# A change to a kernel

A Trainium2 kernel in raw Bass. Each change is traced through the code before it is run; then its result is given, and at the end why.

## The inputs

From the reference program:

~~~python
D_MODEL = 1024
BATCH = 1
SEQ = 512
DEPTH = 1
GDN_HEADS = 4
GDN_HEAD_DIM = 128
GDN_WIDTH = GDN_HEADS * GDN_HEAD_DIM
CONV_WIDTH = 4
CHUNK = 64
SWA_HEADS = 8
SWA_HEAD_DIM = 64
SWA_WIDTH = SWA_HEADS * SWA_HEAD_DIM
DILATED_CONFIGS = ((128, 1), (512, 4), (2048, 16))
BAND_BLOCK = 128
MIX_WIDTH = GDN_WIDTH + SWA_WIDTH
IN_SIZES = (3 * GDN_WIDTH, GDN_WIDTH, GDN_HEADS, GDN_HEADS, SWA_WIDTH, SWA_WIDTH, SWA_WIDTH)
IN_COLS = sum(IN_SIZES)
IN_SPLITS = tuple(int(c) for c in np.cumsum(IN_SIZES)[:-1])
D_FF = 2816
FFN_CONV_WIDTH = 3
RMS_EPS = 1e-6
L2_EPS = 1e-6
SSM_GROUP = 16
SSM_STATE = 64
SSM_WIDTH = D_MODEL // 2
SSM_GROUPS = SSM_WIDTH // SSM_GROUP
HEAD_DIM = 64
N_HEADS = D_MODEL // HEAD_DIM
N_KV = N_HEADS // 4
HPG = N_HEADS // N_KV
ATTN_WIDTH = N_HEADS * HEAD_DIM
KV_WIDTH = N_KV * HEAD_DIM
CMP_BLOCK = 32
CMP_STRIDE = 16
CMP_HIDDEN = 4 * HEAD_DIM
SLC_BLOCK = 64
SLC_TOPK = 16
WINDOW = 512
Q_CHUNK = 64
FORCED_SCORE = 1e4
N_GROUPS = 4
EPS = 1e-6
def setup_inputs(seed=0):
    out = dict(first_inputs(seed))
    for name, value in second_inputs(seed + 1).items():
        if name != "x":
            out[name + "_2"] = value
    return out
def setup_inputs(seed=0):
    import zlib
    import numpy as np
    out = dict(_drawn_inputs(seed))
    spreads = {}
    factors = {'ln1': 2.932,
     'gdn_norm': 5.278,
     'ln2': 3.687,
     'ada_b_2': 3.891,
     'norm1_g_2': 8.0,
     'ssm_lam_re_2': 8.0,
     'ssm_lam_im_2': 5.3,
     'ssm_log_dt_2': 5.835,
     'ssm_b_re_2': 7.019,
     'ssm_b_im_2': 7.405,
     'ssm_c_re_2': 8.0,
     'ssm_c_im_2': 7.351,
     'nsa_cmp_pos_2': 8.0,
     'norm2_g_2': 3.656,
     'moe_b_group_2': 8.0,
     'moe_b_expert_2': 8.0,
     'final_g_2': 2.786}
    for name, (base, spread) in spreads.items():
        noise = np.random.default_rng([zlib.crc32(name.encode()), seed]).standard_normal(out[name].shape)
        drawn = base * np.exp(spread * noise) if base else spread * noise
        out[name] = __import__('jax').numpy.asarray(drawn.astype(out[name].dtype))
    for name, factor in factors.items():
        out[name] = (out[name] * factor).astype(out[name].dtype)
    return out
~~~

## The kernel

This version passes the check below. Parts that the changes do not touch are left out, as marked.

~~~python
import math
from contextlib import ExitStack
import numpy as np
import concourse.bass as bass
from concourse import mybir
F32 = mybir.dt.float32
ALU = mybir.AluOpType
ACT = mybir.ActivationFunctionType
AX = mybir.AxisListType.X
NEG = -1e30
U32 = mybir.dt.uint32
NSLOT = 4
NEXP = 32
NDYN = 7
NBLK = NEXP + NDYN
SKIP = 8192.0
SLOT = 4096
ARENA = 52900
def layout(items):
    at, n = {}, 0
    for name, *shape in items:
        w = int(np.prod(shape))
        at[name] = (n, shape)
        n += w
    return at, n
CONST_ITEMS = [("ident", 128), ("ones", 128), ("triU", 128), ("blk", 128), ("m1", 128), ("mb", 5, 128),
               ("ndist", 512), ("lnc", 512), ("cb", 512), ("cmpm", 4, 32), ("valid", 4), ("iota32", 32),
               ("iota16", 16), ("iota", 128), ("triS", 128), ("tokv", 2, 8), ("pid", 1)]
COLS_ITEMS = [("ln1", 8), ("ln2", 8), ("n1", 8), ("n2", 8), ("cqkv", 4, 12), ("gdn", 1), ("fconv", 3, 22),
# ... lines 30 to 32 left out
CONST_AT, CONST_N = layout(CONST_ITEMS)
COLS_AT, COLS_N = layout(COLS_ITEMS)
def shape_constants():
# ... lines 36 to 38 left out
    def level(b):
        row, col = i[None, :], i[:, None]
        return (row // (2 * b) == col // (2 * b)) & (row // b % 2 == 1) & (col // b % 2 == 0)
# ... lines 42 to 44 left out
    dist = 128 * off + i[:, None] - np.tile(i, 4)[None, :]
# ... lines 46 to 54 left out
    c["iota32"] = np.tile(np.arange(32), (128, 1))
    c["iota16"] = np.tile(np.arange(16), (128, 1))
    c["iota"] = np.tile(i, (128, 1))
# ... lines 58 to 62 left out
class Engine:
    def __init__(self, e, sem):
        self.e, self.sem, self.n, self.seen, self.load = e, sem, 0, {}, 0.0
    def wait(self, *toks):
        for t in toks:
            if t is None:
                continue
            if isinstance(t, list):
                self.wait(*t)
                continue
            sem, v = t
            if v > self.seen.get(sem.name, 0):
                self.e.wait_ge(sem, v)
                self.seen[sem.name] = v
    def mark(self, ins):
        ins.then_inc(self.sem, 1)
        self.n += 1
        return (self.sem, self.n)
    def last(self):
        return (self.sem, self.n) if self.n else None
    def __call__(self, fn, *toks):
        self.wait(*toks, self.last())
        return self.mark(fn(self.e))
def program(nc, I, out, dbg=None, stop=None):
    ctx = ExitStack()
    def sem(name):
        return ctx.enter_context(nc.semaphore(name))
    with ctx:
        M = ctx.enter_context(nc.sbuf_tensor("arena", [128, ARENA], F32))
        PS = ctx.enter_context(nc.psum_tensor("banks", [128, 8, 512], F32))
        V = Engine(nc.vector, sem("s_v"))
        A = Engine(nc.scalar, sem("s_a"))
        G = Engine(nc.gpsimd, sem("s_g"))
        PE = Engine(nc.tensor, sem("s_pe"))
        SY = Engine(nc.sync, sem("s_sy"))
        compute = [V, A, G, PE]
        xs_d = nc.dram_tensor("xs_rows", (512, 1024), F32, kind="Internal").ap()
        y_d = nc.dram_tensor("y_rows", (1024, 1024), F32, kind="Internal").ap()
        top = [0]
        def alloc(*shape):
            n = int(np.prod(shape))
            o = top[0]
            top[0] += n
            assert top[0] <= ARENA, top[0]
            return view(o, *shape)
        def view(o, *shape):
            n = int(np.prod(shape))
            ap = M[:, o:o + n]
            if len(shape) == 2:
                ap = ap.rearrange("p (a b) -> p a b", a=shape[0])
            elif len(shape) == 3:
                ap = ap.rearrange("p (a b c) -> p a b c", a=shape[0], b=shape[1])
            return ap
        def bc(ap, *shape):
            return ap.to_broadcast([128, *shape])
        bank_free = [[] for _ in range(8)]
        bank_held = [False] * 8
        bank_at = [0]
        def take():
            for _ in range(8):
                b = bank_at[0]
                bank_at[0] = (b + 1) % 8
                if not bank_held[b]:
                    bank_held[b] = True
                    PE.wait(bank_free[b])
                    return b, PS[:, b, :]
            raise RuntimeError("banks")
        def give(b, *toks):
            bank_held[b] = False
            bank_free[b] = list(toks)
        ring = [view(alloc_o, SLOT) for alloc_o in range(0, NSLOT * SLOT, SLOT)]
        top[0] = NSLOT * SLOT
# ... lines 135 to 137 left out
        ring_at = [0]
        def stream(src):
            s = next(x % NSLOT for x in range(ring_at[0], ring_at[0] + NSLOT) if ring_free[x % NSLOT] is not None)
            ring_at[0] = (s + 1) % NSLOT
            SY.wait(ring_free[s])
            ring_free[s] = None
            n = src.shape[-1]
            nc.sync.dma_start(ring[s][:, 0:n], src).then_inc(ring_sem[s], 16)
            ring_n[s] += 16
            return s, ring[s], (ring_sem[s], ring_n[s])
        def stream_rows(rows, offset, done, *toks):
            s = next(x % NSLOT for x in range(ring_at[0], ring_at[0] + NSLOT) if ring_free[x % NSLOT] is not None)
            ring_at[0] = (s + 1) % NSLOT
            G.wait(ring_free[s], *toks)
            ring_free[s] = None
            nc.gpsimd.indirect_dma_start(out=ring[s], out_offset=None, in_=rows, in_offset=offset).then_inc(done, 16)
            return s, ring[s]
        def unload(s, tok):
            ring_free[s] = [tok]
        def reserve(slots, *engines):
            for s in slots:
                for e in engines:
                    e.wait(ring_free[s])
                ring_free[s] = None
            return slots[0] * SLOT
        def give_back(slots, *toks):
            for s in slots:
                ring_free[s] = list(toks)
        dma_n = [0]
        def fetch(dst, src, *toks):
            s = sem(f"s_d{dma_n[0]}")
            dma_n[0] += 1
            A.wait(*toks)
            nc.scalar.dma_start(dst, src).then_inc(s, 16)
            return (s, 16)
        stores = []
        def store(dst, src, *toks):
            s = sem(f"s_o{len(stores)}")
            SY.wait(*toks)
            nc.sync.dma_start(dst, src).then_inc(s, 16)
            stores.append((s, 16))
        def fence():
            toks = [e.last() for e in compute]
            for e in compute:
                e.wait(*toks)
        def dump(name, ap, *toks):
            if dbg is not None and name in dbg:
                if len(ap.shape) == 3:
                    ap = ap.rearrange("p a b -> p (a b)")
                store(dbg[name], ap, *toks, *[e.last() for e in compute])
                for e in compute:
                    e.wait(stores[-1])
        def pick(cost_v, cost_a):
            if V.load + cost_v <= A.load + cost_a:
                V.load += cost_v
                return V
            A.load += cost_a
            return A
        def evac(dst, src, *toks, scale=None, bias=None, eng=None):
            n = int(np.prod(src.shape[1:]))
            e = eng or pick(n / 0.96 + 130, n / 1.2 + 190)
            if e is A:
                if bias is not None:
                    return A(lambda e: e.activation(dst, src, ACT.Identity, bias=bias,
                                                    scale=1.0 if scale is None else scale), *toks)
                return A(lambda e: e.activation(dst, src, ACT.Copy, scale=1.0 if scale is None else scale), *toks)
            if scale is None and bias is None:
                return V(lambda e: e.tensor_copy(dst, src), *toks)
            if bias is None:
                return V(lambda e: e.tensor_scalar(dst, src, scale, None, ALU.mult), *toks)
            return V(lambda e: e.tensor_scalar(dst, src, scale, bias, ALU.mult, ALU.add), *toks)
        def group(o, pairs):
            n = len(pairs)
            for k, (l, r) in enumerate(pairs):
                ins = nc.tensor.matmul(o, l, r, start=(k == 0), stop=(k == n - 1))
            return ins
        def tp(o, i, rows=128):
            return nc.tensor.transpose(o, i, ident[0:rows, 0:rows])
        cst = alloc(CONST_N)
        col = alloc(COLS_N)
        def part(base, at, name):
            o, shape = at[name]
            ap = base[:, o:o + int(np.prod(shape))]
            if len(shape) == 2:
                ap = ap.rearrange("p (a b) -> p a b", a=shape[0])
            if len(shape) == 3:
                ap = ap.rearrange("p (a b c) -> p a b c", a=shape[0], b=shape[1])
            return ap
        K = {n: part(cst, CONST_AT, n) for n, *_ in CONST_ITEMS}
        C = {n: part(col, COLS_AT, n) for n, *_ in COLS_ITEMS}
        ident, ones = K["ident"], K["ones"]
        rs_tmp = alloc(32)
        t_cst = fetch(cst, I["consts"])
        t_col = fetch(col, I["cols"])
        for e in compute:
            e.wait(t_cst, t_col)
        def rstd(r, ss, width, eps, *toks):
            n = r.shape[-1]
            m, q = rs_tmp[:, 0:n], rs_tmp[:, 16:16 + n]
            t = V(lambda e: e.tensor_scalar(m, ss, 1.0 / width, eps, ALU.mult, ALU.add), *toks)
            t = A(lambda e: e.activation(r, m, ACT.Sqrt), t)
            V(lambda e: e.reciprocal(r, r), t)
            V(lambda e: e.tensor_tensor(q, r, r, ALU.mult))
            V(lambda e: e.tensor_tensor(q, q, m, ALU.mult))
            V(lambda e: e.tensor_scalar(q, q, -0.5, 1.5, ALU.mult, ALU.add))
            return V(lambda e: e.tensor_tensor(r, r, q, ALU.mult))
        def row_rstd(x, junk, ss, r, tx):
            for t in range(4):
                ta = A(lambda e: e.activation(junk, x[:, t, :], ACT.Square, accum_out=ss[:, t:t + 1]), tx)
            return rstd(r, ss, 1024.0, 1e-6, ta)
        def to_fm(src, dst, nf, tok, scale=None, bias=None, at=0):
            done = []
            for f in range(nf):
                b, p = take()
                PE.wait(tok)
                for t in range(4):
                    ins = tp(p[:, t * 128:(t + 1) * 128], src[:, t, f * 128:(f + 1) * 128])
                tt = PE.mark(ins)
                te = evac(dst[:, at + f, :], p, tt, scale=None if scale is None else scale[:, f:f + 1],
                          bias=None if bias is None else bias[:, f:f + 1])
                give(b, te)
                done.append(te)
            return done
        x_v = lambda name: I[name].rearrange("(t p) d -> p t d", p=128)
        small = alloc(64)
        ss, r4 = small[:, 0:4], small[:, 4:8]
        pbase = top[0]
        yT = alloc(8, 512)
        z = alloc(4, 512)
        cT = alloc(12, 512)
        qbT = alloc(4, 512)
        kbT = alloc(4, 512)
        vb = alloc(4, 512)
        bb = alloc(128)
        mark1 = top[0]
        x = alloc(4, 1024)
        hT = alloc(8, 512)
        pad = [alloc(515) for _ in range(2)]
        acc = [alloc(512) for _ in range(2)]
        tx = fetch(x, x_v("x"))
        tr = row_rstd(x, hT[:, 0:2, :].rearrange("p a b -> p (a b)"), ss, r4, tx)
        for t in range(4):
            eng = G if t % 2 else V
            tr = [tr] if not isinstance(tr, list) else tr
            tr.append(eng(lambda e: e.tensor_scalar(x[:, t, :], x[:, t, :], r4[:, t:t + 1], None, ALU.mult), tr[0]))
        th = to_fm(x, hT, 8, tr, scale=C["ln1"])
        dump("hT", hT)
        def gemm_fm(w, tw, rhs, nk, nsub, trhs, width=512):
            for s in range(nsub):
                b, p = take()
                PE.wait(tw, trhs)
                ins = group(p, [(w[:, k, s * 128:(s + 1) * 128], rhs[:, k, :]) for k in range(nk)])
                yield s, b, p, PE.mark(ins)
        def w8(r, n=512):
            return r[:, 0:8 * n].rearrange("p (k n) -> p k n", k=8)
        for i in range(2):
            V(lambda e: e.memset(pad[i][:, 0:3], 0.0))
        tacc = [None, None]
        for c in range(3):
            sl, r, tw = stream(I["w_in"][c])
            for s, b, p, tm in gemm_fm(w8(r), tw, hT, 8, 4, th):
                f = 4 * c + s
# ... lines 300 to 310 left out
        sl, r, tw = stream(I["w_in"][3])
# ... lines 312 to 316 left out
            give(b, ta)
        unload(sl, PE.last())
        b, p = take()
        for t in range(4):
            ins = group(p[:, 8 * t:8 * t + 8], [(hT[:, k, t * 128:(t + 1) * 128], C["wba"][:, k, :]) for k in range(8)])
        give(b, evac(bb[:, 0:32], p[:, 0:32], PE.mark(ins), eng=V))
        for dst, c in ((qbT, 4), (kbT, 5)):
            sl, r, tw = stream(I["w_in"][c])
            for s, b, p, tm in gemm_fm(w8(r), tw, hT, 8, 4, th):
                give(b, evac(dst[:, s, :], p, tm))
            unload(sl, PE.last())
        sl, r, tw = stream(I["w_in"][6])
        for t in range(4):
            b, p = take()
            PE.wait(tw)
            ins = group(p, [(hT[:, k, t * 128:(t + 1) * 128], w8(r)[:, k, :]) for k in range(8)])
# ... lines 333 to 339 left out
        def run(*parts):
            parts = [p if isinstance(p, tuple) else (p, 1.0) for p in parts]
            due = [0.0] * len(parts)
            live = [True] * len(parts)
            while any(live):
                for n, (g_, rate) in enumerate(parts):
                    due[n] += rate if any(l for m, l in enumerate(live) if m != n) else 1.0
                    while live[n] and due[n] >= 1.0:
                        due[n] -= 1.0
                        live[n] = next(g_, g_) is not g_
        def attention(heads, tables, scratch, finish):
            P = [view(scratch + 512 * i, 512) for i in range(4)]
            T = [view(scratch + 2048 + 512 * i, 512) for i in range(3)]
            st = view(scratch + 3584, 3, 4 * len(heads))
            nu = 4 * len(heads)
            tab, te, tT, tPV, tqk, ob, tx_ = {}, {}, {}, {}, {}, {}, {}
            for i in range(nu + 4):
                yield
                if i < nu:
                    h, t = divmod(i, 4)
                    n = (t + 1) * 128
                    if t == 0:
                        tab[h] = tables(h)
                    q, k, _ = heads[h]
                    b, p = take()
                    ins = nc.tensor.matmul(p[:, 0:n], q[:, t * 128:(t + 1) * 128], k[:, 0:n], start=True, stop=True)
                    tqk[i] = PE.mark(ins)
                    Pi = P[i % 4]
                    t1 = V(lambda e: e.tensor_tensor_reduce(
                        Pi[:, 0:n], p[:, 0:n], tab[h][0][:, 512 - n:512], 0.125, -3e38, ALU.add, ALU.max,
                        st[:, 0, i:i + 1]), tqk[i], tab[h][1], tT.get(i - 4))
                    give(b, t1)
                    t2 = V(lambda e: e.tensor_scalar(st[:, 1, i:i + 1], st[:, 0, i:i + 1], -1.0, None, ALU.mult))
                    te[i] = A(lambda e: e.activation(Pi[:, 0:n], Pi[:, 0:n], ACT.Exp, bias=st[:, 1, i:i + 1],
                                                     accum_out=st[:, 2, i:i + 1]), t2)
                    tx_[i] = te[i]
                j = i - 2
                if 0 <= j < nu:
                    n = (j % 4 + 1) * 128
                    b, p = take()
                    PE.wait(te[j])
                    for s in range(j % 4 + 1):
                        ins = tp(p[:, s * 128:(s + 1) * 128], P[j % 4][:, s * 128:(s + 1) * 128])
                    tT[j] = PE.mark(ins)
                    tc = evac(T[j % 3][:, 0:n], p[:, 0:n], tT[j], tPV.get(j - 3))
                    give(b, tc)
                    te[j] = tc
                j = i - 4
                if 0 <= j < nu:
                    h, t = divmod(j, 4)
                    if t == 0:
                        ob[h] = take()
                    o = ob[h][1][:, t * 64:(t + 1) * 64]
                    PE.wait(te[j])
                    ins = group(o, [(T[j % 3][:, s * 128:(s + 1) * 128], heads[h][2](s)) for s in range(t + 1)])
                    tPV[j] = PE.mark(ins)
                    if t == 3:
                        b, p = ob.pop(h)
                        give(b, finish(h, p[:, 0:256].rearrange("p (t d) -> p t d", t=4), st[:, 2, 4 * h:4 * h + 4],
                                       [tPV[j], tx_[j]]))
        top[0] = mark1
# ... lines 401 to 405 left out
        def swa_table(h):
            return tabs[h % 2], V(lambda e: e.scalar_tensor_tensor(
                tabs[h % 2], K["ndist"], float(2.0 ** -(h + 1)), K["lnc"], ALU.mult, ALU.add))
        def swa_finish(h, o, den, tok):
            t = V(lambda e: e.reciprocal(rden[:, h % 2, :], den), tok)
            return V(lambda e: e.tensor_tensor(yb[:, :, h * 64:(h + 1) * 64], o,
                                               bc(rden[:, h % 2, :].unsqueeze(2), 4, 64), ALU.mult), tok, t)
        heads = []
        for h in range(8):
            o = 64 * (h % 2)
            heads.append((qbT[o:o + 64, h // 2, :], kbT[o:o + 64, h // 2, :],
                          lambda s, h=h: vb[:, s, h * 64:(h + 1) * 64]))
        run(attention(heads, swa_table, scr, swa_finish))
        dump("yb", yb)
        to_fm(yb, yT, 4, V.last(), at=4)
        fence()
        if stop == "swa":
# ... lines 423 to 425 left out
        AT, XT, X = view(o_c, 4, 512), view(o_c + 2048, 4, 512), view(o_c + 4096, 4, 512)
        tmp = [view(o_c + 512 * i, 4, 128) for i in range(8)]
        top[0] = o_c + 6144
# ... lines 429 to 431 left out
        Y, U, O = view(o_q, 4, 512), view(o_q + 2048, 4, 512), view(o_q + 4096, 4, 512)
        KT, BT, QT, DT = alloc(4, 512), alloc(4, 512), alloc(4, 512), alloc(4, 512)
        Vb, Ke, Kd = alloc(4, 512), alloc(4, 512), yT[:, 0:4, :]
        PT, WT = BT, QT
# ... lines 436 to 460 left out
        ins = nc.tensor.matmul(p[:, 16:32], K["blk"], g[:, 1, :], start=True, stop=True)
# ... lines 462 to 470 left out
        junk = [tmp[0].rearrange("p a b -> p (a b)"), DT[:, 0, :]]
# ... lines 472 to 512 left out
        for t in range(4):
            R, E = hv(Y[:, t, :]), hv(U[:, t, :])
# ... lines 515 to 597 left out
        S, vn = X[:, 0, :], X[:, 1, :]
# ... lines 599 to 631 left out
        tr = rstd(g[:, 1, :], g[:, 1, :], 128.0, 1e-6, ta)
# ... lines 633 to 647 left out
        def project_rows(srcT, nk, chunks, resid, *toks, scale=None):
            done = []
            for n in range(2):
                banks = [take() for _ in range(4)]
                for src, k0, kn in chunks[n]:
                    sl, r, tw = stream(src)
                    w = r[:, 0:kn * 512].rearrange("p (k n) -> p k n", k=kn)
                    PE.wait(tw, *toks)
                    for t in range(4):
                        for k in range(kn):
                            ins = nc.tensor.matmul(banks[t][1], srcT[:, k0 + k, t * 128:(t + 1) * 128], w[:, k, :],
                                                   start=(k0 + k == 0), stop=(k0 + k == nk - 1))
                    unload(sl, PE.mark(ins))
                tm = PE.last()
                for t in range(4):
                    b, p = banks[t]
                    dst = resid[:, t, n * 512:(n + 1) * 512]
                    if scale is not None:
                        t0 = V(lambda e: e.tensor_tensor(p, p, scale[:, n * 512:(n + 1) * 512], ALU.mult), tm)
                    tv = V(lambda e: e.tensor_tensor(dst, dst, p, ALU.add), tm)
                    give(b, tv)
                    done.append(tv)
            return done
        top[0] = pbase + 4096
        x = alloc(4, 1024)
        hT = alloc(8, 512)
        xs = alloc(4, 1024)
        tx = fetch(x, x_v("x"), [e.last() for e in compute])
        V.wait(tx)
        td = project_rows(yT, 8, [[(I["w_out"][n], 0, 8)] for n in range(2)], x)
        dump("x2", x)
        def normed(x, xs, hT, gain, bias, *toks):
            A.wait(*toks)
            tr = row_rstd(x, xs[:, 0, :], ss, r4, V.last())
            done = []
            for t in range(4):
                eng = G if t % 2 else V
                done.append(eng(lambda e: e.tensor_scalar(xs[:, t, :], x[:, t, :], r4[:, t:t + 1], None, ALU.mult), tr))
            return to_fm(xs, hT, 8, done, scale=gain, bias=bias)
        th = normed(x, xs, hT, C["ln2"], None)
# ... lines 688 to 691 left out
        pad = [alloc(514) for _ in range(2)]
        acc = [alloc(512) for _ in range(2)]
        for i in range(2):
            V(lambda e: e.memset(pad[i][:, 0:2], 0.0))
        tacc = [None, None]
        tpad = [None, None]
        for c in range(11):
            sl, r, tw = stream(I["w_gu"][c])
            w = w8(r)
            for s in range(2):
                f = 2 * c + s
                i = f % 2
                b, p = take()
# ... lines 705 to 715 left out
                        t = V(lambda e: e.scalar_tensor_tensor(acc[i], pad[i][:, j:j + 512], wj, acc[i], ALU.mult, ALU.add))
                tpad[i] = t
                t = A(lambda e: e.activation(acc[i], acc[i], ACT.Silu), t)
                t = V(lambda e: e.tensor_tensor(act[:, f, :], acc[i], p2, ALU.mult), t, t2)
                give(b2, t)
            unload(sl, PE.last())
        td = project_rows(act, 22, [[(I["w_down"][3 * n + i][:, 0:kn * 512], 8 * i, kn) for i, kn in enumerate((8, 8, 6))]
                                    for n in range(2)], x, V.last())
        dump("x3", x)
        lnf = act[:, 0:2, :].rearrange("p a b -> p (a b)")
        tl = fetch(lnf, I["lnf"], PE.last(), V.last())
        tr = row_rstd(x, hT[:, 0:2, :].rearrange("p a b -> p (a b)"), ss, r4, V.last())
        for t in range(4):
            tv = V(lambda e: e.scalar_tensor_tensor(x[:, t, :], x[:, t, :], r4[:, t:t + 1], lnf, ALU.mult, ALU.mult), tr, tl)
        dump("xb", x)
        fence()
        if stop == "b1":
            SY.wait(*stores)
            return
        xo = pbase + 4096
        top[0] = xo + 4096
        mod = alloc(48)
        cs = alloc(8)
        sc1 = alloc(8)
        sc2 = alloc(8)
        grow = alloc(1024)
        h2T = alloc(8, 512)
        xs = view(pbase, 4, 1024)
        tc = A(lambda e: e.activation(cs, C["c"], ACT.Silu))
        b, p = take()
        PE.wait(tc)
        for c in range(12):
            sl, r, tw = stream(I["ada"][c])
            PE.wait(tw)
            for s in range(4):
                j = 4 * c + s
                ins = group(p[:, j:j + 1], [(w8(r)[:, k, s * 128:(s + 1) * 128], cs[:, k:k + 1]) for k in range(8)])
            unload(sl, PE.mark(ins))
        tmod = V(lambda e: e.tensor_tensor(mod, p[:, 0:48], C["adab"], ALU.add), PE.last())
        give(b, tmod)
        V(lambda e: e.scalar_tensor_tensor(sc1, mod[:, 8:16], 1.0, C["n1"], ALU.add, ALU.mult))
        tmod = V(lambda e: e.scalar_tensor_tensor(sc2, mod[:, 32:40], 1.0, C["n2"], ALU.add, ALU.mult))
        dump("mod", mod)
        def row_of(cols, dst, tmps):
            banks = [take(), take()]
            for f in range(8):
                d = tmps[f % 2]
                tv = V(lambda e: e.tensor_scalar(d, ident, cols[:, f:f + 1], None, ALU.mult), PE.last())
                PE.wait(tv)
                p = banks[f // 4][1]
                PE.mark(nc.tensor.matmul(p[:, (f % 4) * 128:(f % 4 + 1) * 128], ones, d, start=True, stop=True))
            for n in range(2):
                te = evac(dst[:, n * 512:(n + 1) * 512], banks[n][1], PE.last())
                give(banks[n][0], te)
            return te
        th = normed(x, xs, h2T, sc1, mod[:, 0:8], tmod)
        dump("h3T", h2T)
        fence()
        top[0] = xo + 4096 + 48 + 24 + 1024 + 4096
        o_att = top[0]
        att = alloc(4, 1024)
        qT = alloc(8, 512)
        kTs = alloc(4, 512)
        vsw = alloc(4, 512)
        uT = alloc(4, 512)
        gates = alloc(4, 48)
        kcT = alloc(2, 32)
        vcD = alloc(4, 256)
        o_tmp = top[0]
# ... lines 785 to 793 left out
        sl, r, tw = stream(I["w_in2"][2])
        for s, b, p, tm in gemm_fm(w8(r), tw, h2T, 8, 4, th):
            dst = (kc2, vc2)[s // 2]
            for half in range(2):
                gg_ = 2 * (s % 2) + half
                src = p[64 * half:64 * half + 64, :]
                t1 = A(lambda e: e.activation(dst[0:64, gg_, :], src, ACT.Copy), tm, t2 if half else None)
                t2 = V(lambda e: e.tensor_copy(dst[64:128, gg_, 0:511], src[:, 1:512]), t1)
            give(b, t1, t2)
        unload(sl, PE.last())
        sl, r, tw = stream(I["w_in2"][3])
        for s, b, p, tm in gemm_fm(w8(r), tw, h2T, 8, 4, th):
            give(b, evac(kTs[:, s, :], p, tm))
        unload(sl, PE.last())
        sl, r, tw = stream(I["w_in2"][4])
        for t in range(4):
            b, p = take()
            PE.wait(tw)
            ins = group(p, [(h2T[:, k, t * 128:(t + 1) * 128], w8(r)[:, k, :]) for k in range(8)])
            give(b, evac(vsw[:, t, :], p, PE.mark(ins)))
        unload(sl, PE.last())
        sl, r, tw = stream(I["w_in2"][5])
        for s, b, p, tm in gemm_fm(w8(r), tw, h2T, 8, 4, th):
# ... lines 817 to 821 left out
        ta = A(lambda e: e.activation(gates.rearrange("p a b -> p (a b)"), p[:, 0:192], ACT.Sigmoid), PE.mark(ins))
# ... lines 823 to 831 left out
        for kv in range(2):
# ... lines 833 to 851 left out
            b, p = take()
            PE.wait(ta)
            if kv == 0:
                for gi in range(4):
# ... lines 856 to 875 left out
        qv = lambda h: qT[64 * (h // 4 % 2):64 * (h // 4 % 2) + 64, 4 * (h // 8) + h % 4, :]
# ... lines 877 to 880 left out
        for t in range(4):
            S_ = cp[t % 2]
# ... lines 883 to 905 left out
            b, p = take()
            PE.wait(ta)
            for gi in range(4):
                ins = tp(p[:, 128 * gi:128 * gi + 128], Sf[:, 128 * gi:128 * gi + 128])
            te = evac(cpt[t % 2], p, PE.mark(ins))
            give(b, te)
            bs = [take(), take()]
            PE.wait(te)
            for gi in range(4):
                ins = nc.tensor.matmul(bs[gi // 2][1][:, 256 * (gi % 2):256 * (gi % 2) + 256],
# ... lines 916 to 926 left out
        top[0] = o_tmp
        fin = [alloc(4, 64) for _ in range(2)]
        rd = alloc(2, 4)
        heads2 = []
        for br in range(2):
            for h in range(16):
                gi = h // 4
                o = 64 * (gi % 2)
                heads2.append((qv(h), kTs[o:o + 64, 2 * br + gi // 2, :],
                               lambda s, br=br, gi=gi: vsw[:, s, 256 * br + 64 * gi:256 * br + 64 * gi + 64]))
        def fin2(n, o, den, tok):
            br, h = divmod(n, 16)
            V(lambda e: e.reciprocal(rd[:, h % 2, :], den), tok)
            V(lambda e: e.tensor_tensor(rd[:, h % 2, :], rd[:, h % 2, :], gv[:, :, 1 + br, h], ALU.mult))
            f = fin[h % 2]
            tv = V(lambda e: e.tensor_tensor(f, o, bc(rd[:, h % 2, :].unsqueeze(2), 4, 64), ALU.mult), tok, t_fin.get(n - 2))
            dst = att[:, :, 64 * h:64 * h + 64]
            t_fin[n] = G(lambda e: e.tensor_tensor(dst, dst, f, ALU.add), tv)
            return tv
        t_fin = {}
        def ssm():
# ... lines 948 to 950 left out
            EA, EB = view(o + 3072, 2, 16, 16), view(o + 3584, 2, 16, 32)
# ... lines 952 to 958 left out
            RND = 12582912.0
            INV2PI = 0.15915494309189535
            TWOPI = 6.283185
            def wrap(dst, tmp_, *toks):
                V(lambda e: e.tensor_scalar(tmp_, dst, RND, RND, ALU.add, ALU.subtract), *toks)
                return V(lambda e: e.tensor_tensor(dst, dst, tmp_, ALU.subtract))
# ... lines 965 to 1031 left out
            def tables(s):
                if s < 16:
                    ca, sa = bc(EA[:, 0, s, :].unsqueeze(2), 16, 32), bc(EA[:, 1, s, :].unsqueeze(2), 16, 32)
                    cb, sb_ = bc(EB[:, 0, s, :].unsqueeze(1), 16, 32), bc(EB[:, 1, s, :].unsqueeze(1), 16, 32)
                    cl, sl_, g1 = tb[s % 2]
                    G(lambda e: e.tensor_tensor(a3d(cl), ca, cb, ALU.mult), t_v.get(s - 2), t_sin, t_bb)
                    G(lambda e: e.tensor_tensor(a3d(g1), sa, sb_, ALU.mult))
                    G(lambda e: e.tensor_tensor(cl, cl, g1, ALU.subtract))
                    yield
                    G(lambda e: e.tensor_tensor(a3d(sl_), sa, cb, ALU.mult))
                    G(lambda e: e.tensor_tensor(a3d(g1), ca, sb_, ALU.mult))
                    t_g[s] = G(lambda e: e.tensor_tensor(sl_, sl_, g1, ALU.add))
            def inputs(s):
                if s < 16:
                    oo = 32 * (s % 4)
                    pr[s] = []
                    for m in range(2):
                        b, p = take()
                        ins = nc.tensor.matmul(p, bbT[oo:oo + 32, m, 128 * (s // 4):128 * (s // 4) + 128],
                                               uT[oo:oo + 32, s // 4, :], start=True, stop=True)
                        pr[s].append((b, p, PE.mark(ins)))
# ... lines 1053 to 1108 left out
        fin_g = [alloc(512) for _ in range(2)]
        run((attention(heads2, lambda h: (K["cb"], None), scr, fin2), 0.66), (ssm(), 1.0))
        dump("att", att)
        dump("sy", uT)
        give_back([1, 2, 3], *[e.last() for e in compute])
        fence()
        attT = qT
        to_fm(att, attT, 8, [V.last(), G.last()])
        ssT = view(pbase, 4, 512)
        ta = A(lambda e: e.activation(uT.rearrange("p a b -> p (a b)"), uT.rearrange("p a b -> p (a b)"),
                                      ACT.Gelu_apprx_tanh), V.last())
        sl, r, tw = stream(I["glu"])
        w = r[:, 0:2048].rearrange("p (k n) -> p k n", k=4)
        for s, b, p, tm in gemm_fm(w, tw, uT, 4, 4, ta):
# ... lines 1123 to 1129 left out
        top[0] = o_att + 8192
# ... lines 1131 to 1158 left out
                G(lambda e: e.tensor_tensor(mT[:, f, :], mT[:, f, :], tm1[f % 2], ALU.add), t)
            for s_ in (slA, g1_[0], g2_[0]):
                unload(s_, PE.last())
        unload(slS, PE.last())
        dump("mT", mT)
        tro = row_of(mod[:, 16:24], grow, [sg[0][:, 0:128], sg[1][:, 0:128]])
        V.wait(tro)
        td = project_rows(mT, 8, [[(I["w_out2"][n], 0, 8)] for n in range(2)], x, G.last(), scale=grow)
        dump("x4", x)
        fence()
        top[0] = o_att
        xs = view(pbase, 4, 1024)
        hm = h2T
# ... lines 1172 to 1174 left out
        xs_sem = sem("s_xs")
        nc.sync.dma_start(xs_d.rearrange("(t p) d -> p t d", p=128), xs).then_inc(xs_sem, 16)
        txs = (xs_sem, 16)
        tro = row_of(mod[:, 40:48], grow, [alloc(128), alloc(128)])
        V.wait(tro)
        lg = alloc(4, 36)
        b, p = take()
# ... lines 1182 to 1195 left out
        R = lambda i: rt[:, i, :]
        def first_max(vals, n, mx, onehot, tmp_):
            io = bc(K["iota16"][:, 0:n].unsqueeze(1), 4, n)
            V(lambda e: e.tensor_reduce(mx, vals, AX, ALU.max))
            V(lambda e: e.tensor_tensor(onehot, vals, bc(mx.unsqueeze(2), 4, n), ALU.is_equal))
            V(lambda e: e.tensor_scalar(tmp_, onehot, -64.0, 64.0, ALU.mult, ALU.add))
            V(lambda e: e.tensor_tensor(tmp_, tmp_, io, ALU.add))
            V(lambda e: e.tensor_reduce(R(15), tmp_, AX, ALU.min))
            V(lambda e: e.tensor_tensor(onehot, io, bc(R(15).unsqueeze(2), 4, n), ALU.is_equal))
# ... lines 1205 to 1232 left out
        tv = V(lambda e: e.tensor_tensor(mks, mk2[0], mk2[1], ALU.add))
# ... lines 1234 to 1237 left out
        tm = PE.mark(group(p[:, 128:160], [(ones, mks[:, t, :]) for t in range(4)]))
        fl2 = lambda ap: ap.rearrange("p a b -> p (a b)")
        V(lambda e: e.tensor_copy(fl2(pos), p[:, 0:128]), tm)
        tv = V(lambda e: e.tensor_copy(cnt, p[:, 128:160]))
# ... lines 1242 to 1272 left out
        tm = PE.mark(group(p[:, 0:2 * NBLK], [(ohi[n], fl2(ohb[n])) for n in range(8)]))
# ... lines 1274 to 1296 left out
        V.wait(txs)
        A.wait(txs)
        dnr = [alloc(2048) for _ in range(3)]
        dn_sem, gx_sem, yo_sem = [[sem(f"s_{n}{i}") for i in range(3)] for n in ("dn", "gx", "yo")]
        for i in range(3):
            tz = G(lambda e: e.memset(gx[i], 0.0), [e.last() for e in compute])
        G.wait(txs, tidx, tz)
        dn_first = [e.last() for e in compute]
        gu_rows = I["moe_gu"].rearrange("e p n -> (e p) n")
# ... lines 1306 to 1308 left out
        def gather(i):
            if i < NBLK:
                G.wait(t_tp.get(i - 3))
                nc.gpsimd.indirect_dma_start(
                    out=gx[i % 3], out_offset=None, in_=xs_d, in_offset=off(idx[:, 1, i:i + 1]),
                    bounds_check=511, oob_is_err=False).then_inc(gx_sem[i % 3], 16)
        for i in range(NBLK + 2):
            if i < NBLK:
# ... lines 1317 to 1320 left out
                if i < NEXP:
                    sl, r, tw = stream(I["moe_gu"][i])
                    SY.wait(t_dn.get(i - 3), dn_first)
                    nc.sync.dma_start(dnr[i % 3], I["moe_dn"][i]).then_inc(dn_sem[i % 3], 16)
                else:
                    dyn = sem(f"s_dyn{i - NEXP}")
                    sl, r = stream_rows(gu_rows, off(idw[:, i - NEXP:i - NEXP + 1]), dyn, tidw)
                    tw = tdn = (dyn, 32)
                    G.wait(t_dn.get(i - 3))
                    nc.gpsimd.indirect_dma_start(
                        out=dnr[i % 3], out_offset=None, in_=dn_rows,
# ... lines 1332 to 1369 left out
            if j >= 0:
# ... lines 1371 to 1379 left out
                t_dn[j] = PE.last()
                G.wait(te)
                nc.gpsimd.indirect_dma_start(
                    out=y_d, out_offset=off(idx[:, 0, j:j + 1]), in_=yo[j % 3], in_offset=None,
# ... lines 1384 to 1389 left out
            V(lambda e: e.tensor_scalar(yt[:, 0:1024], yt[:, 0:1024], R(5)[:, t:t + 1], None, ALU.mult), ty)
            V(lambda e: e.scalar_tensor_tensor(yt[:, 0:1024], yt[:, 1024:2048], R(6)[:, t:t + 1], yt[:, 0:1024],
                                               ALU.mult, ALU.add))
            V(lambda e: e.tensor_tensor(yt[:, 0:1024], yt[:, 0:1024], grow, ALU.mult))
            V(lambda e: e.tensor_tensor(x[:, t, :], x[:, t, :], yt[:, 0:1024], ALU.add))
        tl = fetch(grow, I["fg"], V.last())
        tr = row_rstd(x, xs[:, 0, :], ss, r4, [V.last(), txs])
        for t in range(4):
            tv = V(lambda e: e.scalar_tensor_tensor(x[:, t, :], x[:, t, :], r4[:, t:t + 1], grow, ALU.mult, ALU.mult), tr, tl)
            store(out[:].rearrange("(t p) d -> t p d", p=128)[t], x[:, t, :], tv)
        SY.wait(*stores)
def lay_out(w):
    f = lambda n: np.asarray(w[n], np.float32)
    def chunks(m, kt=None):
        k, n = m.shape
        return np.ascontiguousarray(m.reshape(k // 128, 128, n // 512, 512).transpose(2, 1, 0, 3)
                                    .reshape(n // 512, 128, -1))
    def tiles(v):
        v = v.reshape(*v.shape[:-1], -1, 128)
        return np.moveaxis(v, -1, 0).reshape(128, -1)
    def rep(v):
        return np.broadcast_to(v.reshape(1, -1), (128, v.size))
# ... lines 1412 to 1434 left out
    def state(v):
        v = v.reshape(16, 128, *v.shape[2:])
        return np.moveaxis(v, 1, 0)
    def diag(v):
        v = v.reshape(16, 2, 64, 16)
        o = np.zeros((16, 2, 64, 2, 16), np.float32)
        for g in range(2):
            o[:, g, :, g, :] = v[:, g]
        return np.moveaxis(o.reshape(16, 128, 32), 1, 0)
# ... lines 1444 to 1469 left out
def kernel(**inputs):
# ... lines 1471 to 1473 left out
    arrays, I = {}, {}
    for name, a in lay_out(inputs).items():
        a = np.ascontiguousarray(a, dtype=np.float32)
        arrays[f"in_{name}"] = a
        I[name] = nc.dram_tensor(f"in_{name}", a.shape, F32, kind="ExternalInput").ap()
    out = nc.dram_tensor("out_0", (512, 1024), F32, kind="ExternalOutput").ap()
# ... lines 1480 to 1483 left out
~~~

## The check

Each version is built for the chip and then run in the instruction-level simulator with its race detector on. The run must end, and the outputs must be finite and agree with the reference within bounds. A version can fail by a data race, a semaphore race, a deadlock, NaN or inf, wrong values, a read of memory that it has not written, or a refusal by the build. The simulator fills memory that was never written with NaN and refuses most reads of bytes that still belong to an earlier tile.

## Change 1, to the kernel above

~~~diff
--- before.py
+++ after.py
@@ -97,6 +97,7 @@
         SY = Engine(nc.sync, sem("s_sy"))
         compute = [V, A, G, PE]
         xs_d = nc.dram_tensor("xs_rows", (512, 1024), F32, kind="Internal").ap()
+        xb_d = nc.dram_tensor("x_rows", (512, 1024), F32, kind="Internal").ap()
         y_d = nc.dram_tensor("y_rows", (1024, 1024), F32, kind="Internal").ap()
         top = [0]
         def alloc(*shape):
@@ -229,6 +230,12 @@
         rs_tmp = alloc(32)
         t_cst = fetch(cst, I["consts"])
         t_col = fetch(col, I["cols"])
+        small = alloc(64)
+        ss, r4 = small[:, 0:4], small[:, 4:8]
+        mod = alloc(48)
+        cs = alloc(8)
+        sc1 = alloc(8)
+        sc2 = alloc(8)
         for e in compute:
             e.wait(t_cst, t_col)
         def rstd(r, ss, width, eps, *toks):
@@ -242,9 +249,14 @@
             V(lambda e: e.tensor_scalar(q, q, -0.5, 1.5, ALU.mult, ALU.add))
             return V(lambda e: e.tensor_tensor(r, r, q, ALU.mult))
         def row_rstd(x, junk, ss, r, tx):
-            for t in range(4):
-                ta = A(lambda e: e.activation(junk, x[:, t, :], ACT.Square, accum_out=ss[:, t:t + 1]), tx)
-            return rstd(r, ss, 1024.0, 1e-6, ta)
+            tx = tx if isinstance(tx, list) and len(tx) == 4 else [tx] * 4
+            for t in (0, 2, 1, 3):
+                if t % 2:
+                    tv = V(lambda e: e.tensor_tensor_reduce(junk[1], x[:, t, :], x[:, t, :], 1.0, 0.0, ALU.mult,
+                                                            ALU.add, ss[:, t:t + 1]), tx[t])
+                else:
+                    ta = A(lambda e: e.activation(junk[0], x[:, t, :], ACT.Square, accum_out=ss[:, t:t + 1]), tx[t])
+            return rstd(r, ss, 1024.0, 1e-6, ta, tv)
         def to_fm(src, dst, nf, tok, scale=None, bias=None, at=0):
             done = []
             for f in range(nf):
@@ -259,14 +271,12 @@
                 done.append(te)
             return done
         x_v = lambda name: I[name].rearrange("(t p) d -> p t d", p=128)
-        small = alloc(64)
-        ss, r4 = small[:, 0:4], small[:, 4:8]
         pbase = top[0]
         yT = alloc(8, 512)
         z = alloc(4, 512)
         cT = alloc(12, 512)
         qbT = alloc(4, 512)
-        kbT = alloc(4, 512)
+        kbT = alloc(8, 512)
         vb = alloc(4, 512)
         bb = alloc(128)
         mark1 = top[0]
@@ -274,8 +284,13 @@
         hT = alloc(8, 512)
         pad = [alloc(515) for _ in range(2)]
         acc = [alloc(512) for _ in range(2)]
-        tx = fetch(x, x_v("x"))
-        tr = row_rstd(x, hT[:, 0:2, :].rearrange("p a b -> p (a b)"), ss, r4, tx)
+        jk = lambda ap: [ap[:, 2 * i:2 * i + 2, :].rearrange("p a b -> p (a b)") for i in range(2)]
+        tx = []
+        for t in range(4):
+            s_x = sem(f"s_x{t}")
+            nc.sync.dma_start(x[:, t, :], x_v("x")[:, t, :]).then_inc(s_x, 16)
+            tx.append((s_x, 16))
+        tr = row_rstd(x, jk(hT), ss, r4, tx)
         for t in range(4):
             eng = G if t % 2 else V
             tr = [tr] if not isinstance(tr, list) else tr
@@ -290,6 +305,17 @@
                 yield s, b, p, PE.mark(ins)
         def w8(r, n=512):
             return r[:, 0:8 * n].rearrange("p (k n) -> p k n", k=8)
+        def padded(dst, s, p, tm):
+            for half in range(2):
+                rows = slice(64 * half, 64 * half + 64)
+                t = evac(dst[rows, 2 * s + half, :], p[rows, :], tm, eng=V)
+            return t
+        def zero_halves(dst, n):
+            for half in range(2):
+                rows = slice(64 - 64 * half, 128 - 64 * half)
+                t = G(lambda e: e.memset(dst[rows].rearrange("p (a b) n -> p a b n", b=2)[:, :, half, :], 0.0))
+            return t
+        zero_halves(kbT, 8)
         for i in range(2):
             V(lambda e: e.memset(pad[i][:, 0:3], 0.0))
         tacc = [None, None]
@@ -320,10 +346,10 @@
         for t in range(4):
             ins = group(p[:, 8 * t:8 * t + 8], [(hT[:, k, t * 128:(t + 1) * 128], C["wba"][:, k, :]) for k in range(8)])
         give(b, evac(bb[:, 0:32], p[:, 0:32], PE.mark(ins), eng=V))
-        for dst, c in ((qbT, 4), (kbT, 5)):
+        for c in (4, 5):
             sl, r, tw = stream(I["w_in"][c])
             for s, b, p, tm in gemm_fm(w8(r), tw, hT, 8, 4, th):
-                give(b, evac(dst[:, s, :], p, tm))
+                give(b, evac(qbT[:, s, :], p, tm) if c == 4 else padded(kbT, s, p, tm))
             unload(sl, PE.last())
         sl, r, tw = stream(I["w_in"][6])
         for t in range(4):
@@ -412,8 +438,7 @@
                                                bc(rden[:, h % 2, :].unsqueeze(2), 4, 64), ALU.mult), tok, t)
         heads = []
         for h in range(8):
-            o = 64 * (h % 2)
-            heads.append((qbT[o:o + 64, h // 2, :], kbT[o:o + 64, h // 2, :],
+            heads.append((qbT[:, h // 2, :], kbT[:, h, :],
                           lambda s, h=h: vb[:, s, h * 64:(h + 1) * 64]))
         run(attention(heads, swa_table, scr, swa_finish))
         dump("yb", yb)
@@ -678,7 +703,8 @@
         dump("x2", x)
         def normed(x, xs, hT, gain, bias, *toks):
             A.wait(*toks)
-            tr = row_rstd(x, xs[:, 0, :], ss, r4, V.last())
+            V.wait(*toks)
+            tr = row_rstd(x, [xs[:, 0, :], xs[:, 1, :]], ss, r4, V.last())
             done = []
             for t in range(4):
                 eng = G if t % 2 else V
@@ -695,6 +721,23 @@
             V(lambda e: e.memset(pad[i][:, 0:2], 0.0))
         tacc = [None, None]
         tpad = [None, None]
+        ada_acc = [alloc(512) for _ in range(2)]
+        t_cs = A(lambda e: e.activation(cs, C["c"], ACT.Silu))
+        t_ada = {}
+        def modulation(c):
+            sl, r, tw = stream(I["ada"][c])
+            ac, w = ada_acc[c % 2], w8(r)
+            V(lambda e: e.tensor_scalar(ac, w[:, 0, :], cs[:, 0:1], None, ALU.mult), tw, t_cs, t_ada.get(c - 2))
+            for k in range(1, 8):
+                t = V(lambda e: e.scalar_tensor_tensor(ac, w[:, k, :], cs[:, k:k + 1], ac, ALU.mult, ALU.add))
+            unload(sl, t)
+            b, p = take()
+            PE.wait(t)
+            for s in range(4):
+                ins = nc.tensor.matmul(p[:, s:s + 1], ac[:, s * 128:(s + 1) * 128], ones[:, 0:1], start=True, stop=True)
+            t_ada[c] = PE.mark(ins)
+            give(b, V(lambda e: e.tensor_tensor(mod[:, 4 * c:4 * c + 4], p[:, 0:4], C["adab"][:, 4 * c:4 * c + 4],
+                                                ALU.add), t_ada[c]))
         for c in range(11):
             sl, r, tw = stream(I["w_gu"][c])
             w = w8(r)
@@ -719,12 +762,14 @@
                 t = V(lambda e: e.tensor_tensor(act[:, f, :], acc[i], p2, ALU.mult), t, t2)
                 give(b2, t)
             unload(sl, PE.last())
+            modulation(c)
+        modulation(11)
         td = project_rows(act, 22, [[(I["w_down"][3 * n + i][:, 0:kn * 512], 8 * i, kn) for i, kn in enumerate((8, 8, 6))]
                                     for n in range(2)], x, V.last())
         dump("x3", x)
         lnf = act[:, 0:2, :].rearrange("p a b -> p (a b)")
         tl = fetch(lnf, I["lnf"], PE.last(), V.last())
-        tr = row_rstd(x, hT[:, 0:2, :].rearrange("p a b -> p (a b)"), ss, r4, V.last())
+        tr = row_rstd(x, jk(hT), ss, r4, V.last())
         for t in range(4):
             tv = V(lambda e: e.scalar_tensor_tensor(x[:, t, :], x[:, t, :], r4[:, t:t + 1], lnf, ALU.mult, ALU.mult), tr, tl)
         dump("xb", x)
@@ -732,27 +777,14 @@
         if stop == "b1":
             SY.wait(*stores)
             return
+        A.wait(tv)
+        sx = sem("s_xb")
+        nc.scalar.dma_start(xb_d.rearrange("(t p) d -> p t d", p=128), x).then_inc(sx, 16)
         xo = pbase + 4096
         top[0] = xo + 4096
-        mod = alloc(48)
-        cs = alloc(8)
-        sc1 = alloc(8)
-        sc2 = alloc(8)
         grow = alloc(1024)
         h2T = alloc(8, 512)
         xs = view(pbase, 4, 1024)
-        tc = A(lambda e: e.activation(cs, C["c"], ACT.Silu))
-        b, p = take()
-        PE.wait(tc)
-        for c in range(12):
-            sl, r, tw = stream(I["ada"][c])
-            PE.wait(tw)
-            for s in range(4):
-                j = 4 * c + s
-                ins = group(p[:, j:j + 1], [(w8(r)[:, k, s * 128:(s + 1) * 128], cs[:, k:k + 1]) for k in range(8)])
-            unload(sl, PE.mark(ins))
-        tmod = V(lambda e: e.tensor_tensor(mod, p[:, 0:48], C["adab"], ALU.add), PE.last())
-        give(b, tmod)
         V(lambda e: e.scalar_tensor_tensor(sc1, mod[:, 8:16], 1.0, C["n1"], ALU.add, ALU.mult))
         tmod = V(lambda e: e.scalar_tensor_tensor(sc2, mod[:, 32:40], 1.0, C["n2"], ALU.add, ALU.mult))
         dump("mod", mod)
@@ -764,18 +796,19 @@
                 PE.wait(tv)
                 p = banks[f // 4][1]
                 PE.mark(nc.tensor.matmul(p[:, (f % 4) * 128:(f % 4 + 1) * 128], ones, d, start=True, stop=True))
+            te = []
             for n in range(2):
-                te = evac(dst[:, n * 512:(n + 1) * 512], banks[n][1], PE.last())
-                give(banks[n][0], te)
+                te.append(evac(dst[:, n * 512:(n + 1) * 512], banks[n][1], PE.last()))
+                give(banks[n][0], te[-1])
             return te
         th = normed(x, xs, h2T, sc1, mod[:, 0:8], tmod)
         dump("h3T", h2T)
         fence()
-        top[0] = xo + 4096 + 48 + 24 + 1024 + 4096
+        top[0] = xo + 4096 + 1024 + 4096
         o_att = top[0]
         att = alloc(4, 1024)
         qT = alloc(8, 512)
-        kTs = alloc(4, 512)
+        kTs = view(xo, 8, 512)
         vsw = alloc(4, 512)
         uT = alloc(4, 512)
         gates = alloc(4, 48)
@@ -801,9 +834,12 @@
                 t2 = V(lambda e: e.tensor_copy(dst[64:128, gg_, 0:511], src[:, 1:512]), t1)
             give(b, t1, t2)
         unload(sl, PE.last())
+        G.wait((sx, 16))
+        V.wait((sx, 16))
+        zero_halves(kTs, 8)
         sl, r, tw = stream(I["w_in2"][3])
         for s, b, p, tm in gemm_fm(w8(r), tw, h2T, 8, 4, th):
-            give(b, evac(kTs[:, s, :], p, tm))
+            give(b, padded(kTs, s, p, tm))
         unload(sl, PE.last())
         sl, r, tw = stream(I["w_in2"][4])
         for t in range(4):
@@ -931,8 +967,7 @@
         for br in range(2):
             for h in range(16):
                 gi = h // 4
-                o = 64 * (gi % 2)
-                heads2.append((qv(h), kTs[o:o + 64, 2 * br + gi // 2, :],
+                heads2.append((qT[:, 4 * (h // 8) + h % 4, :], kTs[:, 4 * br + gi, :],
                                lambda s, br=br, gi=gi: vsw[:, s, 256 * br + 64 * gi:256 * br + 64 * gi + 64]))
         def fin2(n, o, den, tok):
             br, h = divmod(n, 16)
@@ -1112,6 +1147,7 @@
         dump("sy", uT)
         give_back([1, 2, 3], *[e.last() for e in compute])
         fence()
+        tx = fetch(x, xb_d.rearrange("(t p) d -> p t d", p=128), [e.last() for e in compute], (sx, 16))
         attT = qT
         to_fm(att, attT, 8, [V.last(), G.last()])
         ssT = view(pbase, 4, 512)
@@ -1162,7 +1198,7 @@
         unload(slS, PE.last())
         dump("mT", mT)
         tro = row_of(mod[:, 16:24], grow, [sg[0][:, 0:128], sg[1][:, 0:128]])
-        V.wait(tro)
+        V.wait(tro, tx)
         td = project_rows(mT, 8, [[(I["w_out2"][n], 0, 8)] for n in range(2)], x, G.last(), scale=grow)
         dump("x4", x)
         fence()
@@ -1393,7 +1429,8 @@
             V(lambda e: e.tensor_tensor(yt[:, 0:1024], yt[:, 0:1024], grow, ALU.mult))
             V(lambda e: e.tensor_tensor(x[:, t, :], x[:, t, :], yt[:, 0:1024], ALU.add))
         tl = fetch(grow, I["fg"], V.last())
-        tr = row_rstd(x, xs[:, 0, :], ss, r4, [V.last(), txs])
+        A.wait(V.last(), txs)
+        tr = row_rstd(x, [xs[:, 0, :], xs[:, 1, :]], ss, r4, V.last())
         for t in range(4):
             tv = V(lambda e: e.scalar_tensor_tensor(x[:, t, :], x[:, t, :], r4[:, t:t + 1], grow, ALU.mult, ALU.mult), tr, tl)
             store(out[:].rearrange("(t p) d -> t p d", p=128)[t], x[:, t, :], tv)
~~~

### Trace

1. The hunks, in order.
 - `xb_d` is a new DRAM buffer.
 - `mod`, `cs`, `sc1`, `sc2` move before `pbase`, where `small` already stood.
 - `row_rstd` splits its rows between A and V, with two junk tiles.
 - `kbT` grows from 4 to 8 tiles. `x` arrives by four sync DMAs on `s_x0..3`.
 - `padded` and `zero_halves` are new, and SWA heads use 128 rows.
 - `normed` gains `V.wait` and two junk rows.
 - `modulation(c)` replaces the 12-chunk ada loop, with `ada_acc` and one PSUM bank per chunk.
 - `x` is saved to `xb_d` on `s_xb`, `kTs` becomes `view(xo, 8, 512)`, and `x` is fetched again after the SSM.
 - `row_of` returns a list, and the final norm gains an `A.wait`.

2. First norm. `tx` is a list of four pairs, so `row_rstd` keeps it. The order is t=0 on A, 2 on A, 1 on V, 3 on V, each with `tx[t]`. Each DMA has its own semaphore and the wait is for the full 16, which the Trainium skill's page "DMA: Bandwidth & Descriptors" gives as the point where all data landed. A writes `junk[0]` = hT tiles 0-1 and `ss` columns 0 and 2; V writes tiles 2-3 and columns 1 and 3. `rstd` receives `ta, tv`, the last of each engine, so all four columns are ready. G scales rows after `tr[0]`, which follows both engines.

3. Do later callers pass a list of four by accident? `normed` and the lnf call pass `V.last()`, a pair, so it is repeated four times. In the final norm V has done `V.wait(txs)` before MoE and A waits explicitly, so the DMA that reads `xs` is finished before `xs[:, 0]` and `xs[:, 1]` are overwritten. `tensor_tensor_reduce` has the argument order of the attention call: scale 1.0, seed 0.0, MULT then ADD, giving a sum of squares.

4. Padded keys. `zero_halves` with half=0 clears rows 64-127 of even tiles; half=1 clears rows 0-63 of odd tiles. `padded` with s=0 writes rows 0-63 of tile 0 and rows 64-127 of tile 1; s=3 writes tiles 6 and 7. The two sets are disjoint and cover all eight tiles. SWA head h uses `qbT[:, h // 2, :]` and `kbT[:, h, :]`, and h=5 reads tile 5, live rows 64-127, matching its query half. The other query rows meet zeros, and they are finite.

5. Second attention: h=13, br=1 gives gi=3, q tile 4+1=5, key tile 4+3=7. The old key was tile 2+1=3, upper half; `padded` puts s=3, half=1 in tile 7. For h=0, br=0 the tiles are 0 and 0. Both halves agree with `qv`. Memset and copies start at partition 0 or 64, with source and destination on the same rows; the PSUM operand is read only by V.

6. Does PE see the G memsets? For `kbT` the memset is traced before the conv loop, and attention starts after lines 401 to 405, which are left out. For `kTs` lines 823 to 926 intervene, only partly printed. The printed per-tile waits on V's evacuations do not name G. Whether a left-out wait covers it cannot be read; some risk stays.

7. Modulation. For c=0, V waits `tw, t_cs`, forms `ac = w[0]*cs[0]` and adds k=1..7. PE waits `t` and multiplies `ac` columns by `ones[:, 0:1]` four times, summing over partitions; V adds `adab` 0-3. For c=2, `t_ada.get(0)` protects `ada_acc[0]`. c=11 comes after the loop and fills 44-47. The four matmuls each have `start=True` in one bank. The PSUM page says only bits are cleared, not data, so finished columns stay. The slot is unloaded with V's last read and the bank is given with V's read.

8. Removed ada block: its waits covered only its own ring slots and bank. `sc1` now reads `mod` on V after the fence. `act` is complete when `project_rows` waits `V.last()`.

9. Overlay of `x`. `fence()` precedes the save, and `A.wait(tv)` covers the last row. `normed` only reads `x` while the DMA reads it. After the next fence, G and V wait `(sx, 16)` before writing `kTs`, 4096 words, exactly the size of `x`. After the SSM another fence stands, then `fetch` waits all four engines and `sx`, so `xb_d` is complete before it is read. `V.wait(tro, tx)` precedes the residual add, which V alone makes. Later readers follow V.

10. Offsets. The 72 words moved before `pbase` are removed after `xo + 4096`, so `o_att` keeps its address. `kTs` leaves that area and frees 2048 words.

11. Space with `kbT` larger. CONST_N is 3269, so `pbase` = 16384+3269+32+64+72+COLS = 19821+COLS. `mark1` = pbase+20608, and the first phase adds 10246: 50675+COLS, under 52900 if COLS is at most 2225. In the GDN phase `KT, BT, QT, DT, Vb, Ke` take 12288. If they start at `mark1` the end is 52717+COLS, above 52900. Their start is set in lines 425 to 431, of which 425 and 429 to 431 are left out, together with `o_q`. This total cannot be formed; it is the largest open risk, a refusal by the `assert` in `alloc`.

12. FFN phase: `ada_acc` adds 1024 words. `act` is created in left-out lines 688 to 691; placed after `xs`, the end is 50545+COLS, the same kind of margin.

13. `row_of` now returns both evacuations. `V.wait` flattens lists, so half 0 of `grow` on A is also waited for.

14. Weighing: no fault follows from the printed lines. Open are the GDN placement (a refusal) and PE against the G memset (a race). The riskiest new access is the `kTs` write over `x`, closed by `G.wait((sx, 16))` and `V.wait((sx, 16))` after the fence. The forecast is a pass, with the space question holding confidence down.

Verdict before the run: it passes the check (chance of passing: 62 in 100).

### Result

The version passed the check.

## Why change 1 passed

A near version failed with a data race:

~~~text
RaceCondition: Single-core race (core 0)
READ(arena) without proper synchronization with prior op WRITE(arena) which is Activation instruction #533, but this READ is only synchronized with Activation instructions through #532.
Prior Instruction I-9992 : ACT Activation wait:S[s_a]>=525 out=[dt.float32@arena_set+29336:[[52900, 128], [1, 512]]] in=[dt.float32@banks_set+2560:[[4096, 128], [1, 512]], 0, 1, 0] func=ActivationFunctionType.Copy  update:S[s_a]++1
[cut]
~~~

From that version to this one:

~~~diff
--- before.py
+++ after.py
@@ -797,7 +797,8 @@
                 p = banks[f // 4][1]
                 PE.mark(nc.tensor.matmul(p[:, (f % 4) * 128:(f % 4 + 1) * 128], ones, d, start=True, stop=True))
+            te = []
             for n in range(2):
-                te = evac(dst[:, n * 512:(n + 1) * 512], banks[n][1], PE.last())
-                give(banks[n][0], te)
+                te.append(evac(dst[:, n * 512:(n + 1) * 512], banks[n][1], PE.last()))
+                give(banks[n][0], te[-1])
             return te
         th = normed(x, xs, h2T, sc1, mod[:, 0:8], tmod)
~~~

The weak place is `row_of`. `evac` calls `pick`, which chooses V or A by accumulated load, so the two 512-column halves of `grow` can land on different engines. The near version kept only the last token in `te`. With half 0 on A and half 1 on V, `V.wait(tro, tx)` then names no A instruction. The message fits: ACT #533 is a `Copy` from one PSUM bank into 512 arena columns, and the reader is ordered only through #532.

The reader is likely the V multiply by `scale[:, n * 512:(n + 1) * 512]` in `project_rows` for n=0. The message does not name it. The bank tokens come too late: n=0 takes four other banks, and the `row_of` banks return only for n=1.

`te.append(...)` and `return te` keep both tokens, and `Engine.wait` walks the list. The rule comes from the code and the message: a wait on one engine's counter does not by itself order another engine's write.

The older passing kernel also returned only the last token. Likely its loads sent the halves to engines that the wait covered. The change alters the `pick` calls, so that protection was accidental. Its choices are not run here.

On a chip. No chip run of this version is shown, and a pass in the simulator leaves that open.

The trace in hindsight. The forecast was right. Step 13 decided it: both evacuations are returned and waited for, half 0 on A included. Step 14 ranked the `kTs` overlay as riskiest, although the near failure lay in `row_of`.

Step 8 is false: "its waits covered only its own ring slots and bank". The removed block also held `PE.wait(tc)`, which covered A's write of `cs`; `t_cs` in `modulation` replaces it.

The sums in steps 10, 11 and 12 recount correctly. Steps 6, 11 and 12 rested on left-out lines. The pass settles that the build has room and that the simulator found no race between PE and the G memsets. If ACT #533 wrote half 0, `grow` starts at 29336 and COLS is 1323. A GDN end at 52717+COLS would then be 54040, so those tiles cannot all start at `mark1`.

To carry over. Where a helper writes one buffer in pieces through a load-balancing engine picker, check that it returns a token for every piece. Recheck this when a change adds or removes picked work before it, since the engine choices can shift.
